# A change to a kernel

A Trainium2 kernel in raw Bass. Each change is traced through the code before it is run; then its result is given, and at the end why.

## The inputs

From the reference program:

~~~python
D_MODEL = 1024
BATCH = 1
SEQ = 1024
DEPTH = 2
CHUNK = 64
HEAD_DIM = 64
N_HEADS = D_MODEL // HEAD_DIM
A_BLOCK = 128
A_GROUP_CH = 128
A_WIDTH = D_MODEL
A_GROUPS = A_WIDTH // A_GROUP_CH
B_HEADS = N_HEADS
IDX_HEADS = 8
IDX_DIM = 64
TOPK_MAX = 256
Q_BLOCK = 128
C_HEADS = N_HEADS
C_KV_HEADS = N_HEADS // 8
WINDOW = 128
WINDOW_CHUNKS = WINDOW // CHUNK
N_BUCKETS = 32
MAX_DISTANCE = 128
D_FF = 4 * D_MODEL
EPS = 1e-6
N_EVEN = (DEPTH + 1) // 2
N_ODD = DEPTH // 2
EVEN_IN_WIDTHS = (A_WIDTH, A_WIDTH, B_HEADS * HEAD_DIM, HEAD_DIM, HEAD_DIM,
                  IDX_HEADS * IDX_DIM, IDX_DIM, IDX_HEADS)
EVEN_OUT_WIDTH = A_WIDTH + B_HEADS * HEAD_DIM
ODD_IN_WIDTH = C_HEADS * HEAD_DIM + 2 * C_KV_HEADS * HEAD_DIM
kernel_name = "hybrid_streaming_gmlp_dsa_swa_block"
_drawn_inputs = setup_inputs
def setup_inputs(seed: int = 0) -> dict:
    key = jax.random.key(seed)
    ks = jax.random.split(key, 16)
    f32 = jnp.float32
    nrm = lambda k, shape, scale: jax.random.normal(k, shape, f32) * scale
    return {
        "x": nrm(ks[0], (BATCH, SEQ, D_MODEL), 1.0),
        "rel_bias": nrm(ks[1], (N_BUCKETS, N_HEADS), 0.5),
        "norm_g": 1.0 + nrm(ks[2], (DEPTH, 4, D_MODEL), 0.05),
        "ffn_w1": nrm(ks[3], (DEPTH, D_MODEL, D_FF), D_MODEL ** -0.5),
        "ffn_w2": nrm(ks[4], (DEPTH, D_FF, D_MODEL), D_FF ** -0.5),
        "ab_w_in": nrm(ks[5], (N_EVEN, D_MODEL, sum(EVEN_IN_WIDTHS)), D_MODEL ** -0.5),
        "ab_w_out": nrm(ks[6], (N_EVEN, EVEN_OUT_WIDTH, D_MODEL), EVEN_OUT_WIDTH ** -0.5),
        "a_w_s": nrm(ks[7], (N_EVEN, A_GROUPS, A_BLOCK, A_BLOCK), A_BLOCK ** -0.5),
        "a_b_s": 1.0 + nrm(ks[8], (N_EVEN, A_GROUPS, A_BLOCK), 0.01),
        "a_ln_g": 1.0 + nrm(ks[9], (N_EVEN, A_WIDTH), 0.05),
        "a_ln_b": nrm(ks[10], (N_EVEN, A_WIDTH), 0.02),
        "c_w_in": nrm(ks[11], (N_ODD, D_MODEL, ODD_IN_WIDTH), D_MODEL ** -0.5),
        "c_w_out": nrm(ks[12], (N_ODD, C_HEADS * HEAD_DIM, D_MODEL), (C_HEADS * HEAD_DIM) ** -0.5),
        "c_sinks": nrm(ks[13], (N_ODD, C_HEADS), 1.0),
    }
def setup_inputs(seed=0):
    import zlib
    import numpy as np
    out = dict(_drawn_inputs(seed))
    spreads = {}
    factors = {}
    for name, (base, spread) in spreads.items():
        noise = np.random.default_rng([zlib.crc32(name.encode()), seed]).standard_normal(out[name].shape)
        drawn = base * np.exp(spread * noise) if base else spread * noise
        out[name] = __import__('jax').numpy.asarray(drawn.astype(out[name].dtype))
    for name, factor in factors.items():
        out[name] = (out[name] * factor).astype(out[name].dtype)
    return out
~~~

## The kernel

This version passes the check below. Parts that the changes do not touch are left out, as marked.

~~~python
import math
import numpy as np
import concourse.bass as bass
from concourse import mybir
F32 = mybir.dt.float32
F32R = mybir.dt.float32r
U8 = mybir.dt.uint8
I32 = mybir.dt.int32
ALU = mybir.AluOpType
ACT = mybir.ActivationFunctionType
P = 128
T = 1024
D = 1024
# ... lines 14 to 17 left out
TOPK = 256
CHUNK = 64
NB = T // P
KT = D // P
GROUPS = 8
HG = 4
# ... lines 24 to 31 left out
MASKED = 1.0e30
# ... lines 33 to 35 left out
T_Q = T_AV + 8
T_U = T_Q + 8
T_O0 = T_U + 8
# ... lines 39 to 43 left out
LOOK = 3
# ... lines 45 to 47 left out
A_Q = A_SM + 6
A_U = A_Q + 16
# ... lines 50 to 56 left out
B_AV = 0
B_SV = B_AV + 32
B_O0 = B_SV + 16
# ... lines 60 to 94 left out
def program(nc, x, rel_bias, norm_g, gain_cols, w1, w2, w_in, w_out, w_s, b_s, ln_g, ln_b,
            c_in, c_out, sinks, ident_c, onehot_c, out):
    K = 1024
    CONSTS = 8 * K - 160
    def at(name, shape, dt, off):
        return nc.alloc_sbuf_tensor_at(name, shape, dt, offset=BASE_KB + (off if off < CONSTS else off - 160))
# ... lines 101 to 130 left out
    bound = const("sel_bound", [P, 6], I32)
    turn = const("sel_turn", [P, 6], I32)
    above = const("sel_count", [P, 6])
# ... lines 134 to 142 left out
    XT0 = 56 * K
    D0 = 120 * K
# ... lines 145 to 171 left out
    vT = at("v_T", [HD, T], F32, D0 + 58 * K)
    iwT = at("iw_T", [8, T], F32, D0 + 62 * K)
    k2st = at("k_stage", [P, 2, T], F32R, D0 + 66 * K)
    vhl = at("v_stage", [P, NB, 2, HD], F32R, D0 + 74 * K)
    wsT = at("w_s_T", [P, 2, GROUPS, P], F32R, D0 + 78 * K)
    oh = at("onehot", [32, 2, REL_SPAN], F32, D0 + 4 * K)
    flag = at("sel_flag", [P, 2, 1024], U8, D0 + 86 * K)
    lines = at("bias_lines", [48, REL_SPAN], F32, D0 + 86 * K)
    qraw = at("q_raw", [P, 2, 512], F32, D0 + 18 * K)
    q2eo = at("q_split", [P, 2, 2, 512], F32R, D0 + 22 * K)
    gv = at("gelu_v", [P, NB, D], F32, D0 + 30 * K)
    bs2 = at("b_s_split", [33, T], F32R, D0 + 26 * K)
    vln = at("v_ln_split", [P, 2, NB, P], F32R, D0 + 62 * K)
    gu = at("gate_u", [P, T], F32, D0 + 70 * K)
# ... lines 186 to 192 stand in the diff
    k2 = at("k_split", [P, 2, T], F32R, XT0 + 48 * K)
    v2 = at("v_split", [P, NB, 2, HD], F32R, XT0 + 56 * K)
    olo = at("attn_out_low", [HD, 2, 512], F32, XT0 + 60 * K)
    mb = at("mask_bias", [P, 2, 4, 2 * P], F32, D0 + 18 * K)
    qst = at("q_tile", [P, 4, 4, P], F32R, D0 + 60 * K)
# ... lines 198 to 201 left out
    bsraw = at("b_s_rows", [33, T], F32, D0 + 74 * K)
    qst1 = at("q_tile1", [P, 4, 4, P], F32R, XT0 + 48 * K)
    q2eo1 = at("q_split1", [P, 2, 2, 512], F32R, D0 + 20 * K)
    k2b = at("k_split1", [P, 2, 2, T], F32R, D0)
    v2b = at("v_split1", [P, 2, NB, 2, HD], F32R, XT0 + 56 * K)
# ... lines 207 to 223 left out
    ps = nc.alloc_psum_tensor("ps", [P, 8, 512], F32)
    hd = nc.dram_tensor("h_scratch", (T, D), F32, kind="Internal").ap()
    q2d = nc.dram_tensor("q_scratch", (HG * NB, P, 4, P), F32, kind="Internal").ap()
    catd = nc.dram_tensor("cat_scratch", (16, P, 2, T), F32, kind="Internal").ap()
    od = nc.dram_tensor("o_scratch", (T, D), F32, kind="Internal").ap()
    k2d = nc.dram_tensor("k_scratch", (P, 2, T), F32, kind="Internal").ap()
# ... lines 230 to 238 left out
    a_full, a_free = S("a_full"), S("a_free")
    b_full, b_free = S("b_full"), S("b_free")
# ... lines 241 to 254 left out
    mask_ok = S("mask_ok")
# ... lines 256 to 259 left out
    vl_f, vl_hi, vl_lo = S("vl_f"), S("vl_hi"), S("vl_lo")
    ao_f, ao_hi, ao_lo, ao_sp = S("ao_f"), S("ao_hi"), S("ao_lo"), S("ao_spill")
    ws_ok, bsr_ok = S("ws_ok"), S("bs_ok")
    bs_hi = S("bs_hi")
    at_ld, at_ld0 = S("bias_ld"), S("bias_ld_first")
    at_set = S("attn_set")
    qs_ld = [S(f"qs_ld{i}") for i in range(4)]
# ... lines 267 to 278 left out
    o_sp = [S("o_spill0"), S("o_spill1")]
# ... lines 280 to 300 left out
    def tile_done(n):
# ... lines 302 to 310 left out
        if n < T_Q:
            return b_full, B_AV + 8 * ((n - T_AV) // 2 + 1)
        if n < T_U:
            return a_full, A_Q + 2 * (n - T_Q + 1)
        if n < T_O0:
            return a_full, A_U + 2 * (n - T_U + 1)
        if n < T_O0 + 8:
            return fo_full, 16 * ((n - T_O0) // 4 + 1)
        if n < T_F0:
            return b_full, B_O0 + 16 * ((n - T_O0 - 8) // 2 + 1)
        assert not T_F0 <= n < T_P1
        if n < T_O1:
            return a_full, A_P1 + 2 * (n - T_P1 + 1)
        if n < T_F1:
# ... lines 325 to 331 stand in the diff
        if n0 >= T_END:
            return
        act.wait_ge(w_raw[n0 % 4], 16 * (n0 // 4 + 1) + 32 * i)
        if n0 >= 4 and not (T_F0 + 4 <= n0 < T_P1 or T_F1 + 4 <= n0):
            sem, count = tile_done(n0 - 4)
            act.wait_ge(sem, count + i * (steps[0] if sem is a_full else steps[1]))
        nc.scalar.activation(whl[:, n0 % 4, 0, :], wraw[:, n0 % 4, :], ACT.Copy).then_inc(w_hi, 1)
    def split_lo(pool, n0, i=0):
        if n0 >= T_END:
            return
        pool.wait_ge(w_hi, n0 + 1 + 8 * i)
        nc.gpsimd.tensor_tensor(whl[:, n0 % 4, 1, :], wraw[:, n0 % 4, :],
                                whl[:, n0 % 4, 0, :].bitcast(F32), ALU.subtract).then_inc(w_lo, 1)
# ... lines 345 to 348 left out
    def load_tile(sp, n0, src, i=0):
        if n0 >= 4:
            sp.wait_ge(w_lo, n0 - 3 + 8 * i)
        dst = wraw[:, n0 % 4, :]
        if len(src.shape) == 3:
            dst = dst.rearrange("p (k m) -> p k m", k=KT)
        sp.dma_start(dst, src).then_inc(w_raw[n0 % 4], 16)
    def tile_src(n):
        if n < T_AV:
            c = [COL_K, COL_IQ, COL_IQ + 128, COL_IQ + 256, COL_IQ + 384, COL_IKW][n]
            return inv[:, :, c:c + P]
        if n < T_Q:
            return inv[:, :, COL_V + P * (n - T_AV):COL_V + P * (n - T_AV + 1)]
        if n < T_U:
            return inv[:, :, COL_Q + P * (n - T_Q):COL_Q + P * (n - T_Q + 1)]
        if n < T_O0:
            return inv[:, :, COL_U + P * (n - T_U):COL_U + P * (n - T_U + 1)]
        if n < T_F0:
            return w_out[P * (n - T_O0):P * (n - T_O0 + 1), :]
        if T_P1 <= n < T_O1:
            c = ([8, 9] + list(range(8)))[n - T_P1] * P
            return cinv[:, :, c:c + P]
        if T_O1 <= n < T_F1:
            return c_out[P * (n - T_O1):P * (n - T_O1 + 1), :]
        lay, j = (0, n - T_F0) if n < T_P1 else (1, n - T_F1)
        if j < 4:
            return w1v[lay, :, :, j * P:(j + 1) * P]
        return w2[lay, (j - 4) * P:(j - 3) * P, :]
    FIRST = [0, T_F0, T_P1, T_F1]
    GATES_POOL = 6
    def mm(out_ap, stat, mov, start, stop):
        return nc.tensor.matmul(out_ap, stat, mov, start=start, stop=stop)
    def project_tile(pe, n0, na0, i=0, m0=0):
        pe.wait_ge(w_lo, n0 + 1 + 8 * i)
        for th in range(2):
            pe.wait_ge(a_free, na0 + th - 3 + 8 * i)
            project_half(n0, na0 + th, th, m0)
    def project_half(n0, f, th, m0=0, ready=None):
# ... lines 387 to 398 left out
        last.then_inc(a_full, 1)
    def project_first(pe, s):
        for th in range(2):
# ... lines 402 to 513 left out
    def h_buffer(p, last=False):
        return (h_even, h_end if last else h_odd)[p]
    def h_block(p, j, last=False):
# ... lines 517 to 566 left out
    def sp_gains(sp, s):
# ... lines 568 to 571 left out
        row = norm_g[(s - 1) // 2, 1 + 2 * ((s - 1) % 2), :]
# ... lines 573 to 654 left out
    def toeplitz(l, h, n):
        return bass.AP(lined.tensor, (l * HEADS + h) * P * REL_SPAN + P - 1,
                       [[REL_SPAN - 1, P], [P * REL_SPAN, n], [1, 2 * P]])
# ... lines 658 to 665 left out
        def store_pair(p, pair, last=False):
# ... lines 667 to 691 left out
        for th in range(2):
# ... lines 693 to 714 left out
        store_pair(1, slice(13, 14), last=True)
# ... lines 716 to 749 left out
    def load_last_units(sp, c):
        for sem, cols in ((cat_first, slice(0, 2 * P)), (cat_rest, slice(2 * P, T))):
# ... lines 752 to 756 left out
    def sp_out(sp, L):
# ... lines 758 to 760 left out
        for c in range(first, L["chunks"]):
            if c >= first + 2:
                sp.wait_ge(b_full, L["bo"] + 16 * (c - first - 1))
# ... lines 764 to 774 left out
    def sp_program(sp):
# ... lines 776 to 785 left out
        sp.dma_start(k2d, k2st[:].bitcast(F32)).then_inc(kv_sp, 16)
# ... lines 787 to 795 left out
        for n in range(T_AV + 4, T_Q + 4):
            load_tile(sp, n, tile_src(n))
        for m in range(8):
            load_tile(sp, T_Q + 4 + m, tile_src(T_Q + 4 + m))
# ... lines 800 to 821 stand in the diff
        sp_gains(sp, 1)
        sp_attn(sp, 0)
        for s_ in range(2):
            sp.wait_ge(o_sp[s_], 16 + 512)
# ... lines 826 to 830 left out
        for k in range(10):
            load_tile(sp, T_P1 + 4 + k, tile_src(T_P1 + 4 + k))
            if k == 4:
                sp.dma_start(bias1[:], toeplitz(0, 0, HEADS)).then_inc(at_ld, 16)
# ... lines 835 to 837 left out
        for s_ in range(2):
            sp.wait_ge(o_sp[s_], 16 + 1024)
# ... lines 840 to 845 left out
        m, th = divmod(f, 2)
# ... lines 847 to 854 left out
    def pool_program(pool):
# ... lines 856 to 863 left out
        pool.dma_start(wsraw[:].rearrange("t (g s) -> t g s", g=GROUPS), w_s.rearrange("g t s -> t g s")).then_inc(ws_ld, 16)
# ... lines 865 to 868 left out
        pool.wait_ge(b_free, B_AV + 32)
        nc.gpsimd.tensor_tensor(gs2[:], gsum[:, :, 0:2], gsum[:, :, 2:4], ALU.add).then_inc(p_ch, 1)
        pool.wait_ge(p_ch, 1)
        nc.gpsimd.tensor_tensor(negmu[:], gs2[:, :, 0], gs2[:, :, 1], ALU.add).then_inc(p_ch, 1)
        pool.wait_ge(p_ch, 2)
        nc.gpsimd.tensor_scalar(negmu[:], negmu[:], -1.0 / D, None, ALU.mult).then_inc(ln_mu, 1)
        def gains(g):
            vg = gv[:, :, g * P:(g + 1) * P]
            sl = gb[:, 256 * (g % 4):256 * (g % 4) + 256]
            pool.wait_ge(lg_ld[g % 4], 32 * (g // 4 + 1))
            nc.gpsimd.tensor_tensor(vg, vg, sl[:, 0:P].unsqueeze(1).to_broadcast([P, NB, P]), ALU.mult).then_inc(p_ch, 1)
            pool.wait_ge(p_ch, 3 + g)
            nc.gpsimd.tensor_tensor(vg, vg, sl[:, P:2 * P].unsqueeze(1).to_broadcast([P, NB, P]), ALU.add).then_inc(vl_f, 1)
        def mask_bias(g):
            b = g % NB
            wn = min(2, b + 1) * P
            end = mask_off(b) + (b + 1) * P
            m = masks[:, end - wn:end]
            if g >= 2:
                pool.wait_ge(l_free, 4 * (g - 1))
                own_wait(pool)
            nc.gpsimd.tensor_tensor(mb[:, g % 2, :, 0:wn], bias[:, 4 * (g // NB):4 * (g // NB) + 4, 2 * P - wn:2 * P],
                                    m.unsqueeze(1).to_broadcast([P, 4, wn]), ALU.add).then_inc(mb_ok, 1)
            pool.wait_ge(mb_ok, g + 1)
        for m in range(8):
            if m == 5:
                pool.wait_ge(ln_ok, NB)
            if m >= 5:
                gains(m - 5)
            split_lo(pool, T_Q + m + LOOK)
            for f in (2 * m, 2 * m + 1):
# ... lines 900 to 910 stand in the diff
                pool.wait_ge(vl_lo, 1)
                nc.gpsimd.memset(bs2[:].bitcast(F32), 0.0).then_inc(bsr_ok, 1)
                pool.wait_ge(bsr_ok, 1)
                pool.wait_ge(bs_hi, 1)
                nc.gpsimd.tensor_tensor(bs2[32:33, :], bsraw[32:33, :], bs2[32:33, :].bitcast(F32), ALU.subtract).then_inc(bsr_ok, 1)
# ... lines 916 to 933 stand in the diff
        pool_ffn(pool, LAYERS[0])
        pool_norm(pool, 2)
        for n in range(T_P1, T_O1):
            split_lo(pool, n + LOOK)
            if n == T_P1 + 1:
# ... lines 939 to 941 left out
                nc.gpsimd.memset(mask1[0:HD, 0:HD], MASKED).then_inc(p_ch, 1)
                pool.wait_ge(p_ch, 12)
                nc.gpsimd.memset(mask1[0:HD, 3 * HD:4 * HD], MASKED).then_inc(p_ch, 1)
                pool.wait_ge(p_ch, 13)
                nc.gpsimd.memset(mask1[HD:P, 0:2 * HD], MASKED).then_inc(at_set, 1)
                pool.wait_ge(at_set, 1)
            if n == T_P1 + 6:
                pool.wait_ge(at_ld, 32)
                for hg in range(HG):
                    rows = bias1[:, 4 * hg:4 * hg + 4, :]
                    nc.gpsimd.tensor_tensor(rows, rows, mask1[:].unsqueeze(1).to_broadcast([P, 4, 2 * P]), ALU.add).then_inc(bm_ok, 1)
        split_lo(pool, T_O1 + 3)
        pool_attn1(pool)
        pool_out(pool, LAYERS[1])
        pool_norm(pool, 3)
        pool_ffn(pool, LAYERS[1])
# ... lines 958 to 963 stand in the diff
            s = g % 2
            if g + 3 < HG * NB:
                mask_bias(g + 3)
            pool.wait_ge(o_ok, g + 1)
# ... lines 968 to 970 left out
            nc.gpsimd.tensor_tensor(osb[0:HD, s, :], osb[0:HD, s, :], ohl[:, s, 0, :].bitcast(F32), ALU.subtract).then_inc(o_rest, 1)
            pool.wait_ge(o_rest, g + 1)
            nc.gpsimd.tensor_tensor(ohl[:, s, 1, :], osb[0:HD, s, :], olo[:, s, :], ALU.add).then_inc(ol_ok, 1)
            pool.wait_ge(ol_ok, g + 1)
            if i % 2 and b >= NB - 2:
                n = T_O0 + 4 * (i // 2 + 1) + 2 * (b - NB + 2)
                split_lo(pool, n)
                split_lo(pool, n + 1)
                pool.wait_ge(w_lo, n + 2)
    def pool_attn1(pool):
        pool.wait_ge(w_lo, T_O1 + 4)
        for g in range(HG * NB):
# ... lines 983 to 988 left out
            pool.wait_ge(o_sp[s], 16 + 512 + 32 * (g // 2))
            nc.gpsimd.tensor_copy(ohl1[:, s, 0, :], osb1[0:HD, s, :]).then_inc(s1_hi, 1)
            pool.wait_ge(s1_hi, g + 1)
            nc.gpsimd.tensor_tensor(osb1[0:HD, s, :], osb1[0:HD, s, :], ohl1[:, s, 0, :].bitcast(F32), ALU.subtract).then_inc(s1_rest, 1)
            pool.wait_ge(s1_rest, g + 1)
            nc.gpsimd.tensor_tensor(ohl1[:, s, 1, :], osb1[0:HD, s, :], olo1[:, s, :], ALU.add).then_inc(s1_ok, 1)
# ... lines 995 to 1000 left out
    def pool_ffn(pool, L):
# ... lines 1002 to 1006 left out
        def up_low(k, i):
            pool.wait_ge(w1_hi, splits + k + 1 + 14 * i)
            nc.gpsimd.tensor_tensor(w1_split(L, k, 1), w1_operand(L, k), w1_split(L, k, 0).bitcast(F32),
                                    ALU.subtract).then_inc(w1_lo, 1)
        def half_pair(p, i, first=False):
# ... lines 1012 to 1015 left out
            nc.gpsimd.tensor_tensor(a21, a11, a21, ALU.subtract).then_inc(w1_sum, 1)
            up_low(k, i)
            up_low(k + 1, i)
            pool.wait_ge(a_full, w1_slot_free(L, k + 2, first) + 14 * i)
            up_sum(p, 1, i, s2, a22, a21, ALU.subtract)
            up_sum(p, 2, i, a12, s2, a12, ALU.subtract)
            nc.gpsimd.tensor_tensor(a11, s2, a11, ALU.add).then_inc(w1_sum, 1)
# ... lines 1023 to 1032 left out
        def down_low(z):
            g, r = PRODUCTS[z]
            pool.wait_ge(w2_hi, w_high_count(lay, z))
            nc.gpsimd.tensor_tensor(w_split2(z, 1), w_operand2(z), w_split2(z, 0).bitcast(F32),
                                    ALU.subtract).then_inc(w2_lo, 1)
# ... lines 1038 to 1073 left out
    def act_program(act):
# ... lines 1075 to 1179 left out
        def evac_p0(n, th, f):
            cs = slice(th * 512, (th + 1) * 512)
            act.wait_ge(a_full, f + 1)
            b = ps[:, f % 4, :]
            if n == 0:
                nc.scalar.activation(k2st[0:HD, 0, cs], b[0:HD], ACT.Copy)
                nc.scalar.activation(k2st[HD:P, 0, cs], b[0:HD], ACT.Copy)
                nc.scalar.activation(vT[:, cs], b[HD:P], ACT.Copy).then_inc(a_hi, 1)
            elif n < 5:
                nc.scalar.activation(iq2[0:HD, 2 * n - 2, cs], b[0:HD], ACT.Copy)
                nc.scalar.activation(iq2[HD:P, 2 * n - 1, cs], b[HD:P], ACT.Copy).then_inc(a_hi, 1)
# ... lines 1191 to 1206 left out
        act.wait_ge(a_full, A_SM + 1)
        nc.scalar.activation(vhl[:, :, 0, :], ps[:, A_SM % 4, :].rearrange("p (b d) -> p b d", b=NB), ACT.Copy).then_inc(a_hi, 1)
        for k in range(2):
            f = A_SM + 2 + k
            act.wait_ge(a_full, f + 1)
            nc.scalar.activation(wsT[:, 0, 4 * k:4 * k + 4, :], ps[:, f % 4, :].rearrange("p (g t) -> p g t", g=4), ACT.Copy).then_inc(a_hi, 1)
# ... lines 1213 to 1222 left out
        for cp in range(4):
            split_hi(act, T_AV + 2 * cp + LOOK)
            for t in range(NB):
                f = B_AV + 8 * cp + t
                act.wait_ge(b_full, f + 1)
                nc.scalar.activation(gv[:, t, cp * 256:(cp + 1) * 256], ps[:, 4 + f % 4, 0:256], ACT.Gelu,
                                     accum_out=gsum[:, t, cp:cp + 1]).then_inc(b_free, 1)
# ... lines 1230 to 1232 left out
        for t in range(NB):
            link(nc.scalar.activation(gu[:], gv[:, t, :], ACT.Square, bias=negmu[:, t:t + 1], accum_out=sqv[:, t:t + 1]))
        nc.scalar.activation(sdv[:], sqv[:], ACT.Sqrt, scale=1.0 / D, bias=epst[:, 0:1]).then_inc(ln_sq, 1)
        for m in range(8):
            split_hi(act, T_Q + m + LOOK)
            for f in (2 * m, 2 * m + 1):
                s = f % 2
                act.wait_ge(a_full, A_Q + f + 1)
                if f >= 2:
                    act.wait_ge(q_lo, f - 1)
                    act.wait_ge(q_sp[s], 64 * (f // 2))
                nc.scalar.activation(qraw[:, s, :], ps[:, (A_Q + f) % 4, :], ACT.Copy, scale=-HD ** -0.5).then_inc(a_free, 1)
                act.wait_ge(a_free, A_Q + f + 1)
                nc.scalar.activation(q2eo[:, s, 0, :], qraw[:, s, :], ACT.Copy).then_inc(q_hi, 1)
            if m >= 3 and m < 5:
# ... lines 1248 to 1265 stand in the diff
                nc.scalar.activation(bs2[0:1, :], bsraw[0:1, :], ACT.Copy)
                nc.scalar.activation(bs2[32:33, :], bsraw[32:33, :], ACT.Copy).then_inc(bs_hi, 1)
                act.wait_ge(bsr_ok, 2)
# ... lines 1269 to 1280 stand in the diff
        norm(1)
        act_ffn(act, LAYERS[0], xn_raw)
        norm(2)
        act.wait_ge(h_st, 256)
        def evac_p1(k, th, f):
            cs = slice(th * 512, (th + 1) * 512)
            act.wait_ge(a_full, f + 1)
            b = ps[:, f % 4, :]
            if k == 0:
                for kv in range(2):
                    for half in range(2):
                        last = nc.scalar.activation(k2b[half * HD:(half + 1) * HD, kv, 0, cs], b[kv * HD:(kv + 1) * HD], ACT.Copy)
                last.then_inc(a_hi, 1)
            elif k == 1:
                act.wait_ge(a_free, f)
                nc.scalar.activation(vT1[:, cs], b, ACT.Copy).then_inc(a_free, 1)
            else:
# ... lines 1298 to 1301 left out
                nc.scalar.activation(q2eo1[:, s, 0, :], b, ACT.Copy, scale=-HD ** -0.5).then_inc(a_hi, 1)
# ... lines 1303 to 1313 left out
        for k in range(2):
            f = A_SM1 + k
            act.wait_ge(a_full, f + 1)
# ... lines 1317 to 1327 left out
    def load_q(act, qt, b, n):
        act.dma_start(qt[:, b % 4].bitcast(F32), q2d[n]).then_inc(qs_ld[b % 4], 16)
    def act_attn0(act):
        def exps(g, j):
# ... lines 1332 to 1334 left out
            nc.scalar.activation(ls[:, s, j, 0:w], ls[:, s, j, 0:w], ACT.Exp, scale=-1.0,
                                 bias=nmx[:, s, j:j + 1], accum_out=rsum[:, s, j:j + 1]).then_inc(p_ok, 1)
        def out_high(g):
            act.wait_ge(o_ok, g + 1)
            act.wait_ge(o_sp[g % 2], 16 + 32 * (g // 2))
            nc.scalar.activation(ohl[:, g % 2, 0, :], osb[0:HD, g % 2, :], ACT.Copy).then_inc(oh_ok, 1)
# ... lines 1341 to 1343 left out
        for g in range(HG * NB):
            i, b = divmod(g, NB)
            more = g + 1 < HG * NB
            todo = list(range(4)) if more else []
            for st in range(KEYS0[b]):
                x, y = X0[g] + st, X0[g] + g + st
# ... lines 1350 to 1355 stand in the diff
                if g and st == min(2, KEYS0[b] - 1):
                    out_high(g - 1)
            act.wait_ge(d_full, g + 1)
            if g >= 2:
                act.wait_ge(o_ok, g - 1)
            nc.scalar.activation(rec[:, g % 2, :], ps[:, 4 + (X0[g] + g + KEYS0[b]) % 2, :], ACT.Copy).then_inc(d_free, 1)
# ... lines 1362 to 1371 left out
    def act_attn1(act):
# ... lines 1373 to 1376 left out
        def exps(g, j):
# ... lines 1378 to 1380 left out
            nc.scalar.activation(exps1[:, s, j, lo_:hi_], logits1[:, s, j, lo_:hi_], ACT.Exp, scale=-1.0,
                                 bias=nmx[:, s, j:j + 1], accum_out=rsum[:, s, j:j + 1]).then_inc(e1_ok, 1)
# ... lines 1383 to 1385 left out
        for g in range(HG * NB):
            s = g % 2
            q = T_BASE1[g]
            if g % NB:
                act.wait_ge(t1_full, q + 1)
                act.wait_ge(o1_full, g - 1)
                nc.scalar.activation(pS1[0:HD, s, :], ps[0:HD, 4 + q % 2, :], ACT.Copy).then_inc(t1_hi, 1)
# ... lines 1393 to 1396 left out
            nc.scalar.activation(pL1[:, s, 0, :], ps[:, 4 + q % 2, :], ACT.Copy).then_inc(t1_hi, 1)
# ... lines 1398 to 1403 left out
            nc.scalar.activation(rec1[:, s, :], ps[:, 3, :], ACT.Copy).then_inc(d1_free, 1)
# ... lines 1405 to 1409 left out
    def act_ffn(act, L, xn_raw):
# ... lines 1411 to 1413 left out
        def relu(j, th):
            f = first_pos(sn, j, th)
            act.wait_ge(a_full, f + 1)
# ... lines 1417 to 1420 left out
        def x_sum_high(count, k):
            act.wait_ge(x_ok, 12 * lay + count)
            for e in range(2):
                nc.scalar.activation(xsum_hi[k][:, 2 * e:2 * e + 2, :], xsum[:, k, 2 * e:2 * e + 2, :], ACT.Copy).then_inc(x_hi, 1)
# ... lines 1425 to 1474 left out
        def squares_of(p, o, blocks, i, last=False):
# ... lines 1476 to 1482 left out
        def round_(i, last=False):
# ... lines 1484 to 1509 left out
    def dve_program(dve):
# ... lines 1511 to 1650 left out
        nc.vector.memset(masks[0:HD, mask_off(1) + 3 * HD:mask_off(1) + 4 * HD], MASKED).then_inc(mask_ok, 2)
# ... lines 1652 to 1674 left out
        dve.wait_ge(a_full, A_SM + 2)
        nc.vector.tensor_copy(iwk[:], ps[:, (A_SM + 1) % 4, 0:NB * 8].rearrange("p (b h) -> p b h", b=NB)).then_inc(a_free, 1)
        for k in range(2):
            f = A_SM + 2 + k
            dve.wait_ge(a_hi, hi_count["sm"] + 2 + k)
            lo(wsT[:, 1, 4 * k:4 * k + 4, :], ps[:, f % 4, :].rearrange("p (g t) -> p g t", g=4), wsT[:, 0, 4 * k:4 * k + 4, :]).then_inc(a_free, 1)
        dve.wait_ge(a_free, A_SM + 4)
        nc.vector.memset(wsT[HD:P, 0, :, 0:HD].bitcast(F32), 0.0)
        nc.vector.memset(wsT[HD:P, 1, :, 0:HD].bitcast(F32), 0.0).then_inc(ws_ok, 1)
        for k in range(2):
            f = A_SM + 4 + k
            dve.wait_ge(a_full, f + 1)
            nc.vector.tensor_copy(lines[32 * k:32 * k + HEADS, :], ps[0:HEADS, f % 4, 0:REL_SPAN]).then_inc(a_free, 1)
        dve.wait_ge(a_full, A_SM + 6)
        for n in range(len(SCORES)):
# ... lines 1690 to 1693 left out
            if h == 0:
                nc.vector.tensor_scalar(m, rl[:, n % 2, 0:w], iwk[:, b, 0:1], None, ALU.mult).then_inc(rl_used, 1)
            else:
                dve.wait_ge(rl_used, n - 1)
                nc.vector.scalar_tensor_tensor(m, rl[:, n % 2, 0:w], iwk[:, b, h:h + 1], m, ALU.mult, ALU.add).then_inc(rl_used, 1)
# ... lines 1699 to 1703 left out
        def tick(ins):
            ins.then_inc(tk, 1)
            issued[0] += 1
            return issued[0]
        def row(b):
            return masks[:, mask_off(b):mask_off(b) + (b + 1) * P]
        def count(k, op, bounds):
            n = issued[0]
            dve.wait_ge(tk, max(bounds, n - 1))
            return tick(nc.vector.tensor_scalar(flag[:, n % 2, 0:(picks[k] + 1) * P], row(picks[k]), bound[:, k:k + 1].bitcast(F32), None,
                                                op, ALU.add, accum_out=above[:, k:k + 1]))
        def normalizer():
            dve.wait_ge(ln_sq, 1)
            rstd(rsv, sdv, sqv)
            nc.vector.tensor_tensor(nmr[:], negmu[:], rsv[:], ALU.mult).then_inc(ln_nm, 1)
# ... lines 1719 to 1736 stand in the diff
        for bit in range(31, -1, -1):
            for k in range(len(picks)):
                counted = count(k, ALU.is_ge, bounds)
            dve.wait_ge(tk, counted)
            turned = tick(nc.vector.tensor_scalar(turn[:], above[:], float(TOPK), -1.0 if bit == 31 else float(1 << bit),
                                                  ALU.is_lt, ALU.mult))
            dve.wait_ge(tk, turned)
            if bit:
                bounds = tick(nc.vector.scalar_tensor_tensor(bound[:], bound[:], 1 << (bit - 1), turn[:], ALU.bitwise_xor, ALU.bitwise_xor))
            else:
# ... lines 1747 to 1758 stand in the diff
        dve_ffn(dve, LAYERS[0], xn_low, link)
        last_chunk_and_norm(2)
        def low_p1(n, th, f, hi):
            cs = slice(th * 512, (th + 1) * 512)
            b = ps[:, f % 4, :]
# ... lines 1764 to 1770 left out
            else:
                s = q1_slot(2 * (n - 2) + th)[0]
                dve.wait_ge(a_free, f)
                nc.vector.scalar_tensor_tensor(q2eo1[:, s, 1, :], b, -HD ** -0.5, q2eo1[:, s, 0, :].bitcast(F32),
                                               ALU.mult, ALU.subtract).then_inc(a_free, 1)
# ... lines 1776 to 1797 left out
    def dve_attn0(dve):
# ... lines 1799 to 1801 left out
        def far(g, j):
# ... lines 1803 to 1812 left out
            nc.vector.tensor_tensor_reduce(out=ls[:, s, j, 0:w - 2 * P], in0=source(g, j)[:, 0:w - 2 * P],
                                           in1=masks[:, mask_off(b):mask_off(b) + w - 2 * P],
                                           scale=1.0, scalar=FAR, op0=ALU.add, op1=ALU.min,
                                           accum_out=mx[:, s, j:j + 1]).then_inc(far_ok, 1)
        def near(g, j):
            b, s = g % NB, g % 2
# ... lines 1819 to 1826 stand in the diff
            own_wait(dve)
            nc.vector.tensor_tensor_reduce(out=ls[:, s, j, w - wn:w], in0=source(g, j)[:, w - wn:w],
                                           in1=mb[:, s, j, 0:wn],
                                           scale=1.0, scalar=so_far, op0=ALU.add, op1=ALU.min,
                                           accum_out=nmx[:, s, j:j + 1]).then_inc(l_free, 1)
        def take_fill(k):
# ... lines 1833 to 1839 left out
            nc.vector.tensor_tensor(part[:, k % 2, :], ps[:, 7, :], first_part[:, k % 2, :], ALU.add).then_inc(fo_free, 1)
        def probs_low(g, st):
            x, y = X0[g] + st, X0[g] + g + st
            dve.wait_ge(c_hi, x + 1)
            nc.vector.tensor_tensor(pT[:, x % 4, 1, :], ps[:, 4 + y % 2, :], pT[:, x % 4, 0, :].bitcast(F32),
                                    ALU.subtract).then_inc(c_free, 1)
# ... lines 1846 to 1848 left out
        for g in range(HG * NB):
# ... lines 1850 to 1876 left out
            nc.vector.tensor_tensor(osb[:, s, :], ps[:, 6, :], rec[:, s, :], ALU.mult).then_inc(o_ok, 1)
    def dve_attn1(dve):
        def logits(g, j):
# ... lines 1880 to 1890 left out
            nc.vector.tensor_tensor_reduce(out=logits1[:, s, j, lo_:hi_], in0=ps[:, (4 * g + j) % 3, 0:w],
                                           in1=bias1[:, head, 2 * P - w:2 * P],
                                           scale=1.0, scalar=nsink[:, head:head + 1], op0=ALU.add, op1=ALU.min,
                                           accum_out=nmx[:, s, j:j + 1]).then_inc(l1_free, 1)
        def probs_low(dst, bank, high, q):
            dve.wait_ge(t1_hi, q + 1)
            nc.vector.tensor_tensor(dst, bank, high.bitcast(F32), ALU.subtract).then_inc(t1_free, 1)
# ... lines 1898 to 1951 left out
    def dve_ffn(dve, L, xn_low, link):
# ... lines 1953 to 1976 left out
        def pair(p, i, bank0, last=False):
# ... lines 1978 to 2065 left out
        dve.wait_ge(b_free, L["bf"] + 112)
# ... lines 2067 to 2069 left out
    def pe_program(pe):
# ... lines 2071 to 2080 left out
        last.then_inc(a_full, 1)
# ... lines 2082 to 2084 left out
        last.then_inc(a_full, 1)
        for k in range(2):
# ... lines 2087 to 2090 left out
            last.then_inc(a_full, 1)
        pe.wait_ge(oh_ld, 16)
        for k in range(2):
            f += 1
            pe.wait_ge(a_free, f - 3)
            nc.tensor.matmul(ps[0:HEADS, f % 4, 0:REL_SPAN], relb[:], oh[:, k, :], start=True, stop=True).then_inc(a_full, 1)
# ... lines 2097 to 2104 left out
        for cp in range(4):
# ... lines 2106 to 2108 left out
            for t in range(NB):
                f = B_AV + 8 * cp + t
                if f >= 4:
                    pe.wait_ge(b_free, f - 3)
                o = ps[:, 4 + f % 4, 0:256].rearrange("p (a m) -> p a m", a=2)
                for kt in range(KT):
                    xh = xt[:, t // 4, 0, kt, (t % 4) * P:(t % 4 + 1) * P]
                    xl = xt[:, t // 4, 1, kt, (t % 4) * P:(t % 4 + 1) * P]
                    wh = whl[:, s:s + 2, 0, kt * P:(kt + 1) * P]
                    wl = whl[:, s:s + 2, 1, kt * P:(kt + 1) * P]
                    mm(o, xh, wh, kt == 0, False)
                    mm(o, xh, wl, False, False)
                    last = mm(o, xl, wh, False, kt == KT - 1)
# ... lines 2122 to 2148 stand in the diff
        project_first(pe, 2)
        for n in range(T_P1 + 4, T_O1):
            project_tile(pe, n, A_P1 + 2 * (n - T_P1))
        pe.wait_ge(a_free, A_SM1)
        for k in range(2):
            for b in range(4):
                last = nc.tensor.transpose(ps[:, (A_SM1 + k) % 4, b * P:(b + 1) * P], vT1[:, (4 * k + b) * P:(4 * k + b + 1) * P], ident[:])
            last.then_inc(a_full, 1)
# ... lines 2157 to 2185 left out
    def pe_attn0(pe):
        pe.wait_ge(o_sp[0], 16)
        def logits(g, j):
            b, n = g % NB, 4 * g + j
            if j == 0:
                pe.wait_ge(qs_ld[b % 4], 16 * (g // 4 + 1))
            if n >= 2:
                pe.wait_ge(l_free, n - 1)
            qk(q_first[:, b, 1, j, :] if g < 4 else qst[:, b % 4, j, :], k2, KEYS0[b] * P, n % 2).then_inc(l_full, 1)
# ... lines 2195 to 2207 left out
        def bank(y):
# ... lines 2209 to 2217 left out
        def denominators(g):
            o = bank(X0[g] + g + KEYS0[g % NB])
# ... lines 2220 to 2224 left out
        def values(g, st):
            x = X0[g] + st
            pe.wait_ge(c_free, x + 1)
            if st == 0 and g:
                pe.wait_ge(o_ok, g)
            vv = v2[:, st, :, :].rearrange("p l d -> p (l d)")
            mm(ps[:, 6, :], vv, pT[:, x % 4, 0, :], st == 0, False)
# ... lines 2232 to 2237 stand in the diff
            fills = fill_plan(g)
            for _ in range(LEAD0 if todo else 0):
                logits(g + 1, todo.pop(0))
            if 0 in fills:
# ... lines 2242 to 2256 left out
            if g == 0:
                pe.wait_ge(o_sp[1], 16)
            values(g, keys - 1)
    def pe_attn1(pe):
        def logits(g, j):
            b, n, w = g % NB, 4 * g + j, WIDTH1[g % NB]
            first = (b + 1) * P - w
            if j == 0:
                pe.wait_ge(qs_ld[b % 4], 128 + 16 * (g // 4 + 1))
# ... lines 2266 to 2270 left out
            mm(o, qst1[:, b % 4, j, :], kk[:, 1, first:first + w], False, True).then_inc(l1_full, 1)
# ... lines 2272 to 2336 left out
    def pe_ffn(pe, L):
        lay = L["lay"]
        def up_product(k, i, bank0):
# ... lines 2340 to 2344 left out
            bank = ps[:, (bank0 + k) % 4, :]
# ... lines 2346 to 2441 left out
~~~

## The check

Each version is built for the chip and then run in the instruction-level simulator with its race detector on. The run must end, and the outputs must be finite and agree with the reference within bounds. A version can fail by a data race, a semaphore race, a deadlock, NaN or inf, wrong values, a read of memory that it has not written, or a refusal by the build. The simulator fills memory that was never written with NaN and refuses most reads of bytes that still belong to an earlier tile. The race detector takes semaphore waits and drains, with what follows from them, as order. Queue order serves between TensorE's matmuls and transposes, except in the row-tile case below; on another engine it does not order a compute instruction's write after an earlier compute instruction's read, whatever the distance. It also counts as data races, when nothing orders them, two engines on one PSUM bank and 32-partition quadrant, reads included; two matmuls from different row tiles of one tiling mode into one bank and quadrant; and two Pool instructions in which different Q7 cores both read or both write the same 16 partitions, the cores being counted from each operand's start partition. A wait on an engine's compute instruction covers its earlier compute instructions. Most reads of SBUF or PSUM bytes last written under another tensor's name are refused, padding included.

## Change 1, to the kernel above

~~~diff
--- before.py
+++ after.py
@@ -186,7 +186,10 @@
     svs = at("sv_sb", [P, T], F32, D0 + 74 * K)
     aohl = at("a_out_split", [P, 2, T], F32R, D0 + 18 * K)
     q_first = at("q_tile_first", [P, 4, 2, 4, P], F32R, XT0)
-    aohl_last = at("a_out_split_last", [P, 2, T], F32R, XT0 + 24 * K)
+    aohl_6 = at("a_out_split_6", [P, 2, T], F32R, D0 + 38 * K)
+    aohl_7 = at("a_out_split_7", [P, 2, T], F32R, D0 + 52 * K)
+    vln_7 = at("v_ln_split_7", [P, 2, NB, P], F32R, XT0 + 40 * K)
+    gu_7 = at("gate_u_7", [P, T], F32, XT0 + 60 * K)
     wsraw = gb
     ls = at("logits", [P, 2, 4, T], F32, XT0)
     bias = at("bias", [P, HEADS, 2 * P], F32, XT0 + 32 * K)
@@ -325,7 +328,11 @@
             return fo_full, 48
         assert False
     def gate_split(g):
-        return aohl_last if g == GROUPS - 1 else aohl
+        return aohl_7 if g == 7 else aohl_6 if g == 6 else aohl
+    def v_ln(g):
+        return vln_7 if g == 7 else vln
+    def gate_in(g):
+        return gu_7 if g == 7 else gu
     def own_wait(eng):
         eng.sem_inc(passed[eng.engine], 1)
     def split_hi(act, n0, i=0, steps=(8, 32)):
@@ -800,22 +807,26 @@
             for f in (2 * m, 2 * m + 1):
                 spill_q(sp, f, q_lo, f + 1, q2eo, f % 2)
         for g in range(GROUPS):
-            load_tile(sp, T_U + 4 + g, tile_src(T_U + 4 + g))
+            if g < GROUPS - 1:
+                load_tile(sp, T_U + 4 + g, tile_src(T_U + 4 + g))
             if g < 4:
                 sp.wait_ge(vl_f, g + 1)
                 load_gain(g + 4)
-            if g == GROUPS - 1:
+            if g == GROUPS - 2:
+                load_tile(sp, T_U + 4 + g + 1, tile_src(T_U + 4 + g + 1))
                 sp.wait_ge(a_full, A_U + 16)
                 sp.wait_ge(kv_sp, 32)
                 sp.wait_ge(line_sp, 32)
-                sp.dma_start(k2[:].bitcast(F32), k2d).then_inc(o_sp[0], 16)
                 for s_ in range(2):
                     sp.wait_ge(q_sp[s_], 512)
-                for b in range(4):
+                sp.dma_start(q_first[:, 0, 1].bitcast(F32), q2d[0]).then_inc(qs_ld[0], 16)
+                sp.dma_start(bias[:, 0:4], toeplitz(1, 0, 4)).then_inc(at_ld0, 16)
+                sp.dma_start(k2[:].bitcast(F32), k2d).then_inc(o_sp[0], 16)
+                for b in range(1, 4):
                     sp.dma_start(q_first[:, b, 1].bitcast(F32), q2d[b]).then_inc(qs_ld[b], 16)
-                    if b == 0:
-                        sp.dma_start(bias[:, 0:4], toeplitz(1, 0, 4)).then_inc(at_ld0, 16)
                 sp.dma_start(v2[:].bitcast(F32), vd).then_inc(o_sp[1], 16)
+            if g == GROUPS - 1:
+                sp.wait_ge(b_full, B_SV + 16)
                 sp.dma_start(bias[:, 4:HEADS], toeplitz(1, 4, HEADS - 4)).then_inc(at_ld, 16)
             sp.wait_ge(ao_lo, g + 1)
             sp.dma_start(catd[g], gate_split(g)[:].bitcast(F32)).then_inc(ao_sp, 16)
@@ -900,11 +911,14 @@
                 pool.wait_ge(q_hi, f + 1)
                 s = f % 2
                 nc.gpsimd.tensor_tensor(q2eo[:, s, 1, :], qraw[:, s, :], q2eo[:, s, 0, :].bitcast(F32), ALU.subtract).then_inc(q_lo, 1)
-        for g in range(GROUPS):
-            split_lo(pool, T_U + g + LOOK)
+        def v_low(g):
             vg = gv[:, :, g * P:(g + 1) * P]
             pool.wait_ge(vl_hi, g + 1)
-            nc.gpsimd.tensor_tensor(vln[:, 1], vg, vln[:, 0].bitcast(F32), ALU.subtract).then_inc(vl_lo, 1)
+            nc.gpsimd.tensor_tensor(v_ln(g)[:, 1], vg, v_ln(g)[:, 0].bitcast(F32), ALU.subtract).then_inc(vl_lo, 1)
+        for g in range(GROUPS):
+            if g < GROUPS - 1:
+                v_low(g)
+                split_lo(pool, T_U + g + LOOK)
             if g == 0:
                 for s in range(2):
                     pool.wait_ge(q_sp[s], 512)
@@ -916,18 +930,20 @@
                 pool.wait_ge(bsr_ok, 2)
             if g + 3 < GROUPS:
                 gains(g + 3)
-            if g == GROUPS - 1:
+            if g == GROUPS - 2:
+                v_low(g + 1)
+                split_lo(pool, T_U + g + 1 + LOOK)
                 pool.wait_ge(at_ld0, 16)
-                pool.wait_ge(ao_sp, 16 * (GROUPS - 1))
+                pool.wait_ge(ao_sp, 16 * g)
                 pool.wait_ge(mask_ok, 2)
                 mask_bias(0)
+            if g == GROUPS - 1:
+                mask_bias(1)
             if g < GATES_POOL:
                 pool.wait_ge(b_free, B_SV + 2 * (g + 1))
                 nc.gpsimd.tensor_tensor(gu[:], svs[:], gu[:], ALU.mult).then_inc(ao_f, 1)
             pool.wait_ge(ao_hi, g + 1)
-            nc.gpsimd.tensor_tensor(gate_split(g)[:, 1], gu[:], gate_split(g)[:, 0].bitcast(F32), ALU.subtract).then_inc(ao_lo, 1)
-        mask_bias(1)
-        split_lo(pool, T_O0 + 3)
+            nc.gpsimd.tensor_tensor(gate_split(g)[:, 1], gate_in(g)[:], gate_split(g)[:, 0].bitcast(F32), ALU.subtract).then_inc(ao_lo, 1)
         pool_attn0(pool, mask_bias)
         pool_out(pool, LAYERS[0])
         pool_norm(pool, 1)
@@ -958,6 +974,7 @@
     def pool_attn0(pool, mask_bias):
         pool.wait_ge(mask_ok, 8)
         mask_bias(2)
+        split_lo(pool, T_O0 + 3)
         pool.wait_ge(at_ld, 16)
         for g in range(HG * NB):
             i, b = divmod(g, NB)
@@ -1248,18 +1265,29 @@
                 act.wait_ge(ln_nm, 1)
                 for t in range(4 * (m - 3), 4 * (m - 3) + 4):
                     nc.scalar.activation(gv[:, t, :], gv[:, t, :], ACT.Identity, scale=rsv[:, t:t + 1], bias=nmr[:, t:t + 1]).then_inc(ln_ok, 1)
-        for g in range(GROUPS):
-            split_hi(act, T_U + g + LOOK)
+        def v_high(g):
             act.wait_ge(vl_f, g + 1)
-            if g:
+            if g == 7:
+                act.wait_ge(a_full, A_U + 16)
+            elif g:
                 act.wait_ge(b_full, B_SV + 2 * g)
-            nc.scalar.activation(vln[:, 0], gv[:, :, g * P:(g + 1) * P], ACT.Copy).then_inc(vl_hi, 1)
-            if g:
-                act.wait_ge(ao_lo, g)
+            nc.scalar.activation(v_ln(g)[:, 0], gv[:, :, g * P:(g + 1) * P], ACT.Copy).then_inc(vl_hi, 1)
+        def gate_gelu(g):
             for th in range(2):
                 f = A_U + 2 * g + th
                 act.wait_ge(a_full, f + 1)
-                nc.scalar.activation(gu[:, th * 512:(th + 1) * 512], ps[:, f % 4, :], ACT.Gelu).then_inc(a_free, 1)
+                nc.scalar.activation(gate_in(g)[:, th * 512:(th + 1) * 512], ps[:, f % 4, :], ACT.Gelu).then_inc(a_free, 1)
+        for g in range(GROUPS):
+            if g < GROUPS - 1:
+                v_high(g)
+                split_hi(act, T_U + g + LOOK)
+                if g:
+                    act.wait_ge(ao_lo, g)
+                gate_gelu(g)
+            if g == GROUPS - 2:
+                v_high(g + 1)
+                split_hi(act, T_U + g + 1 + LOOK)
+                gate_gelu(g + 1)
             if g == 0:
                 act.wait_ge(bs_ld, 32)
                 act.wait_ge(bsr_ok, 1)
@@ -1269,12 +1297,14 @@
             for h in range(2):
                 f = B_SV + 2 * g + h
                 act.wait_ge(b_full, f + 1)
-                nc.scalar.activation(svs[:, h * 512:(h + 1) * 512], ps[:, 4 + f % 4, :], ACT.Copy).then_inc(b_free, 1)
+                nc.scalar.activation(svs[:, h * 512:(h + 1) * 512], ps[:, 4 + f % 2, :], ACT.Copy).then_inc(b_free, 1)
             act.wait_ge(ao_f, g + 1)
             act.wait_ge(a_free, A_U + 2 * g + 2)
-            if 0 < g < GROUPS - 1:
+            if 0 < g < 6:
                 act.wait_ge(ao_sp, 16 * g)
-            nc.scalar.activation(gate_split(g)[:, 0], gu[:], ACT.Copy).then_inc(ao_hi, 1)
+            elif g:
+                act.wait_ge(vl_lo, 8)
+            nc.scalar.activation(gate_split(g)[:, 0], gate_in(g)[:], ACT.Copy).then_inc(ao_hi, 1)
         split_hi(act, T_O0 + 3)
         act_attn0(act)
         act_out(act, LAYERS[0])
@@ -1350,6 +1380,8 @@
                 act.wait_ge(c_full, x + 1)
                 if x >= 4:
                     act.wait_ge(pv_done, x - 3)
+                if x == 2:
+                    act.wait_ge(ao_sp, 16 * GROUPS)
                 nc.scalar.activation(pT[:, x % 4, 0, :], ps[:, 4 + y % 2, :], ACT.Copy).then_inc(c_hi, 1)
                 if todo and st >= 1:
                     exps(g + 1, todo.pop(0))
@@ -1719,18 +1751,21 @@
         def select(k):
             b = picks[k]
             w = (b + 1) * P
-            greater, equal = flag[:, 0, 0:w], flag[:, 1, 0:w]
+            equal = flag[:, 1, 0:w]
+            at_bound = bound[:, k:k + 1].bitcast(F32)
+            rank = ps[:, 6:8, :].rearrange("p a n -> p (a n)")[:, 0:w]
+            unused = turn[:, k:k + 1].bitcast(F32)
             dve.wait_ge(tk, issued[0])
-            tick(nc.vector.tensor_scalar(greater, row(b), bound[:, k:k + 1].bitcast(F32), None, ALU.is_gt, ALU.add, accum_out=above[:, k:k + 1]))
-            n = tick(nc.vector.tensor_scalar(equal, row(b), bound[:, k:k + 1].bitcast(F32), None, ALU.is_equal))
+            tick(nc.vector.tensor_scalar(flag[:, 0, 0:w], row(b), at_bound, None, ALU.is_gt, ALU.add, accum_out=above[:, k:k + 1]))
+            n = tick(nc.vector.tensor_scalar(equal, row(b), at_bound, None, ALU.is_equal, ALU.add, accum_out=unused))
             dve.wait_ge(tk, n)
-            n = tick(nc.vector.tensor_tensor_scan(row(b), equal, equal, above[:, k:k + 1], ALU.add, ALU.bypass))
+            n = tick(nc.vector.tensor_tensor_scan(rank, equal, rank, above[:, k:k + 1], ALU.add, ALU.bypass))
             dve.wait_ge(tk, n)
-            n = tick(nc.vector.scalar_tensor_tensor(row(b), row(b), float(TOPK), equal, ALU.is_le, ALU.mult))
+            n = tick(nc.vector.scalar_tensor_tensor(rank, rank, float(TOPK), equal, ALU.is_gt, ALU.mult))
             dve.wait_ge(tk, n)
-            n = tick(nc.vector.tensor_tensor(row(b), row(b), greater, ALU.add))
+            n = tick(nc.vector.scalar_tensor_tensor(row(b), row(b), at_bound, rank, ALU.is_lt, ALU.add))
             dve.wait_ge(tk, n)
-            nc.vector.tensor_scalar(row(b), row(b), 0.5, MASKED, ALU.is_lt, ALU.mult).then_inc(mask_ok, 1)
+            nc.vector.tensor_scalar(row(b), row(b), MASKED, None, ALU.mult, ALU.add, accum_out=unused).then_inc(mask_ok, 1)
         dve.wait_ge(line_sp, 32)
         dve.wait_ge(v_ch, chain[0])
         bounds = tick(nc.vector.memset(bound[:], 0))
@@ -1747,12 +1782,14 @@
                 bounds = tick(nc.vector.tensor_tensor(bound[:], bound[:], turn[:], ALU.bitwise_xor))
             if bit == 18:
                 normalizer()
+        dve.wait_ge(b_free, B_AV + 32)
+        tick(nc.vector.memset(ps[:, 6:8, :], 0.0))
         for k in range(len(picks)):
             select(k)
         for g in range(GATES_POOL, GROUPS):
             dve.wait_ge(a_free, A_U + 2 * (g + 1))
             dve.wait_ge(b_free, B_SV + 2 * (g + 1))
-            nc.vector.tensor_tensor(gu[:], svs[:], gu[:], ALU.mult).then_inc(ao_f, 1)
+            nc.vector.tensor_tensor(gate_in(g)[:], svs[:], gate_in(g)[:], ALU.mult).then_inc(ao_f, 1)
         dve_attn0(dve)
         dve_out(dve, LAYERS[0])
         last_chunk_and_norm(1)
@@ -1819,8 +1856,6 @@
             w = KEYS0[b] * P
             wn = min(2, b + 1) * P
             so_far = FAR
-            if g == 1 and j == 2:
-                dve.wait_ge(ao_sp, 16 * GROUPS)
             if b >= 2:
                 dve.wait_ge(far_ok, 4 * ((NB - 2) * (g // NB) + b - 2) + j + 1)
                 so_far = mx[:, s, j:j + 1]
@@ -2122,27 +2157,29 @@
                 last.then_inc(b_full, 1)
         for m in range(8):
             project_tile(pe, T_Q + m, A_Q + 2 * m)
+        project_tile(pe, T_U, A_U)
         for g in range(GROUPS):
-            project_tile(pe, T_U + g, A_U + 2 * g)
+            if g + 1 < GROUPS:
+                project_tile(pe, T_U + g + 1, A_U + 2 * (g + 1))
             if g == 0:
                 pe.wait_ge(ws_ok, 1)
                 pe.wait_ge(bsr_ok, 2)
             pe.wait_ge(vl_lo, g + 1)
+            vl = v_ln(g)
             for h in range(2):
                 f = B_SV + 2 * g + h
-                pe.wait_ge(b_free, f - 3)
-                bank = ps[:, 4 + f % 4, :]
+                pe.wait_ge(b_free, f - 1)
+                bank = ps[:, 4 + f % 2, :]
                 o = bank.rearrange("p (a t) -> p a t", a=4)
                 mm(o, ones_r[:], bs2[:, g * P:(g + 1) * P].unsqueeze(1).to_broadcast([33, 4, P]), True, False)
                 for a in range(4):
                     b = 4 * h + a
                     oo = bank[:, a * P:(a + 1) * P]
-                    mm(oo, vln[:, 0, b, :], wsT[:, 0, g, :], False, False)
-                    mm(oo, vln[:, 0, b, :], wsT[:, 1, g, :], False, False)
-                    last = mm(oo, vln[:, 1, b, :], wsT[:, 0, g, :], False, a == 3)
+                    mm(oo, vl[:, 0, b, :], wsT[:, 0, g, :], False, False)
+                    mm(oo, vl[:, 0, b, :], wsT[:, 1, g, :], False, False)
+                    last = mm(oo, vl[:, 1, b, :], wsT[:, 0, g, :], False, a == 3)
                 last.then_inc(b_full, 1)
         pe.wait_ge(a_free, A_N1)
-        pe.wait_ge(b_free, B_O0)
         pe_attn0(pe)
         pe_out(pe, LAYERS[0])
         pe_ffn(pe, LAYERS[0])
@@ -2232,6 +2269,7 @@
             mm(ps[:, 6, :], vv, pT[:, x % 4, 1, :], False, st == KEYS0[g % NB] - 1).then_inc(pv_done, 1)
         for j in range(4):
             logits(0, j)
+        pe.wait_ge(b_free, B_O0)
         for g in range(HG * NB):
             keys = KEYS0[g % NB]
             todo = list(range(4)) if g + 1 < HG * NB else []
~~~

### Trace

1. Hunks in order.
- Buffers: `aohl_last` goes. New are `aohl_6` (D0+38K..46K), `aohl_7` (D0+52K..60K), `vln_7` (XT0+40K..48K) and `gu_7` (XT0+60K..64K), selected by `gate_split`, `v_ln`, `gate_in`.
- SP: the last tile load and the `q_first`, `bias[:, 0:4]`, `k2`, `v2` loads move to g=6. `bias[:, 4:HEADS]` now follows `b_full >= B_SV+16`.
- Pool: `v_low(7)` and `mask_bias(0)` at g=6, `mask_bias(1)` at g=7, `split_lo(T_O0+3)` into `pool_attn0`.
- ACT: `v_high(7)` and `gate_gelu(7)` at g=6. `svs` reads banks 4/5. New waits `vl_lo >= 8` and, at x=2, `ao_sp >= 128`.
- DVE: `select` ranks in banks 6:8 after a memset. The `ao_sp` wait in `near` goes.
- PE: projection runs one group ahead, gate matmuls use banks 4/5, and `b_free >= B_O0` moves behind `logits(0, j)`.

2. Placement. `gv` spans D0+30K..62K as 8 blocks of 4 KiB. `aohl_6` covers blocks 2–3, `aohl_7` half of block 5 and block 6. The last `gv` readers are Pool's `v_low(7)` and ACT's `v_high(7)`. ACT writes the high halves after `act.wait_ge(vl_lo, 8)`. That count follows `pool.wait_ge(vl_hi, 8)`, so ACT's own read is covered too. Pool's low-half write follows `ao_hi >= g+1`, which follows that wait.

`vln_7` and `gu_7` lie inside the 64 KiB from XT0, where `xt` appears to sit; its allocation is left out. Both first writes follow `a_full >= A_U+16`, the last projection: `v_high(7)` waits on it and `gate_gelu(7)` comes later on ACT. `vln_7` overlaps `bias` heads 8–15 (XT0+40K..48K). SP loads those after `b_full >= B_SV+16`, the last reader of `vln_7`. Heads 0–3 end at XT0+36K, and `k2`, `v2` end at XT0+60K, clear of both new buffers.

3. Does the look-ahead projection deadlock?
- g=0: PE projects T_U, then T_U+1, needing `w_lo >= T_U+2` and `a_free >= A_U-1, A_U`, all from the Q loop. Then `vl_lo >= 1` and `bsr_ok >= 2` come from Pool's g=0 block, the latter after ACT's `gate_gelu(0)`.
- g=3: projecting T_U+4 needs `w_lo >= T_U+5` (`split_lo` at g=1) and `a_free >= A_U+5, A_U+6` (`gate_gelu(2)`). ACT's `v_high(3)` needs `b_full >= B_SV+6`, already given.
- g=6: ACT runs `v_high(6)`, `split_hi(T_O0+1)`, `gate_gelu(6)`, then `v_high(7)` on `a_full >= A_U+16`. PE's projection of T_U+7 needs only `w_lo >= T_U+8` (g=4) and `a_free >= A_U+12` (g=5). `split_hi(T_O0+2)` needs `tile_done(T_U+6)` = A_U+14 and a load. SP's load of T_O0+3 waits on `w_lo >= T_O0`, from `split_lo(T_U+7)` at g=4.
- Pool at g=6 waits on `at_ld0 >= 16`, which SP issues before `ao_lo >= 7`. It also waits on `ao_sp >= 96`, from spills 0..5. SP at g=7 reaches `b_full >= B_SV+16` after `ao_lo >= 7`, and PE supplies it once `svs` of group 6 is copied.

Every wait resolves.

4. `ao_sp` counts. Spill g is issued after `ao_lo >= g+1`. Spill 6 needs Pool's subtract at g=6, which follows Pool's own `ao_sp >= 96`. For g=1..5 ACT's `ao_sp >= 16*g` gates the next spill. Spills 6 and 7 can be in flight together, but nothing printed waits on 112, and 128 is the full total.

`mb` (D0+18K..26K) overlays `aohl`. `mask_bias(0)` writes it after `ao_sp >= 96`, which covers spill 5, the last reader.

5. Banks 4/5. With `f = B_SV+2g+h`, PE waits `b_free >= f-1`, the copy of f−2, which used the same bank. For f=32, 33 this is 31, 32, covering V steps 28, 29 in banks 4, 5. Attention uses banks `4 + y % 2` after the moved `b_free >= B_O0`. `logits(0, j)` passes `n % 2` to `qk`, whose body is left out; `a_free >= A_N1` still precedes it.

6. Banks 6:8. ACT last reads them in the V phase, and the memset follows `b_free >= B_AV+32`. PE's gate phase no longer writes them. `select` opens with `dve.wait_ge(tk, issued[0])`, so the scan reads `rank` after the memset. For k>0 it waits on the earlier ticked reads of `rank`; the unticked last instruction touches only `row` and `unused`. PE's next write of bank 6, in `values`, follows `c_free`, a later DVE increment, which covers the earlier DVE work. Bank 7's fill lines are left out.

7. `svs` and `gu` at g=6, 7. Does ACT's `svs` copy of group 7 overtake DVE's read for group 6? ACT passes `ao_f >= 7` at g=6 first. `gate_gelu(6)` follows `ao_lo >= 6`. At g=7 the dropped `ao_lo` wait guarded `gu`, and group 7 writes `gu_7` instead. DVE's multiply needs `a_free >= A_U+16` and `b_free >= B_SV+16`, both reachable.

8. Removed waits.
- `near`'s `ao_sp` wait guarded `aohl_last` at XT0+24K, under `ls[:, 1, 2:4]`. That buffer is gone. Its replacement holds `pT` slot 2 until both late spills land; `pT`'s offset is left out.
- `olo` overlays `gu_7`, whose last reader is Pool's subtract at g=7. The `olo` writer is left out.
- `ls[:, 0]` (XT0..16K) against `q_first`: block b holds index 1 at 4b+2K..4b+4K, with placement unchanged by the diff.
- `load_tile(T_O0+3)` fills `wraw`, and its `split_lo` still waits on `w_hi`.

9. Values in `select`. The scan gives rank = count above + running count of equals, since `bypass` ignores the second input. Then `(rank > 256) * equal` marks surplus ties, and `(row < bound) + rank` is 1 for dropped keys and 0 for kept ones. The two terms are disjoint, and multiplying by MASKED gives the old mask. `row` is finite, so `is_lt` is the complement of greater-or-equal. `turn` is last read by the final `bounds` tick, which the opening wait covers. Both `unused` writes of one k are separated by `tk` waits.

10. Operand legality. The Trainium skill's page "PSUM — Partial Sum Buffer" allows VectorE one tensor input from PSUM and 4-byte writes. The scan has `equal` in SBUF and `rank` in PSUM; the two `scalar_tensor_tensor` calls each have one PSUM tensor; all writes are fp32. `rank` spans two banks for w>512. The Trainium skill's page "Advanced Engine Details and Errata" says trn2 reads several banks in one instruction. The page "SBUF — State Buffer" records VectorE writes running into the next bank of the same partition. A memset into PSUM is a 4-byte write.

11. Weighing. No printed line leaves a cycle, an ambiguous count or an unordered overlap. The riskiest new access is `aohl_6`/`aohl_7` written over live `gv`, closed by `act.wait_ge(vl_lo, 8)`. Next is `bias[:, 4:HEADS]` over `vln_7`, closed by `sp.wait_ge(b_full, B_SV + 16)`. The remaining doubt lies in left-out attention buffers and bank 7. The version is expected to pass.

Verdict before the run: it passes the check (chance of passing: 66 in 100).

### Result

The version passed the check.

## Why change 1 passed

A near version read memory that it had not written, or went out of bounds:

~~~text
RuntimeError: Attempt to read data for psum tensor ps (id: 1) accessed memory that's partially uninitialized
~~~

From that version to this one:

~~~diff
--- before.py
+++ after.py
@@ -1784,4 +1784,5 @@
                 normalizer()
         dve.wait_ge(b_free, B_AV + 32)
+        tick(nc.vector.memset(ps[:, 6:8, :], 0.0))
         for k in range(len(picks)):
             select(k)
~~~

The change moves the tie ranking in `select` out of `row(b)` and into `rank = ps[:, 6:8, :]`. The first use is `tensor_tensor_scan(rank, equal, rank, above[:, k:k + 1], ALU.add, ALU.bypass)`, which names `rank` as an input. The earlier scan took `equal, equal` and read no PSUM.

The printed V-phase matmuls write only `ps[:, 4 + f % 4, 0:256]`. Rows reach `w = (b + 1) * P`, up to 1024 with `NB` = 8, so `rank` covers columns 256 to 511 of bank 6. The gate matmuls that filled whole banks `4 + f % 4` now use `4 + f % 2`.

The line that keeps it right is `tick(nc.vector.memset(ps[:, 6:8, :], 0.0))`. It follows `dve.wait_ge(b_free, B_AV + 32)`, which orders it after ACT's last V-phase read. The scan follows it through `dve.wait_ge(tk, issued[0])`.

Without that line the near version stops on `ps` "partially uninitialized". The message names no instruction; the scan is the likely reader. The deciding rule comes from the message: most reads of unwritten bytes are refused. If the scan is the reader, that holds even for an operand under `ALU.bypass`. Nothing printed here says whether the chip's result depends on that operand, and no chip run without the memset is shown.

The trace in hindsight. Steps 6 and 10 decided it. Step 6 ordered the memset before the scan but never said why it is needed: the printed V-phase writes cover 256 of 512 columns. Step 11 left it out of the riskiest accesses.

Step 2 is false once: "`aohl_7` half of block 5 and block 6". It spans D0+52K to 60K, and block 7 starts at D0+58K, so half of block 7 is covered too. The same `vl_lo >= 8` wait closes it.

Steps 2, 5, 6 and 8 rested on left-out lines: `xt`, `qk`, bank 7, `pT`, `olo`. Step 9 assumed what `bypass` does. The pass settles these for the simulator only.

To carry over. When a change moves scratch data into PSUM banks and an instruction names that scratch as an input, even under `ALU.bypass`, check that every column it addresses was written before the first read. Recount which columns the earlier matmuls actually filled.
